# Reordering the MoE look-ahead gather and row copy in the last expert pair and the overflow units (PE and VectorE)

A Trainium2 kernel in raw Bass, reviewed for correctness before it was run.

## The reference

~~~python
import math
import jax, jax.numpy as jnp
from jax import lax
import numpy as np
D_MODEL = 1024
BATCH = 1
SEQ = 256
DEPTH = 2
HEAD_DIM = 64
ROPE_DIM = 16
ROPE_THETA = 500000.0
GRID_W = 64
NA_HEADS = 8
NA_WIN_R = 8
NA_WIN_C = 16
NA_QCOL_BLOCK = 16
NA_KCOL_SPAN = 32
DIFF_HEADS = 4
DIFF_V_DIM = 128
DIFF_Q_BLOCK = 128
DIL_PATTERNS = ((128, 1), (512, 4), (2048, 16))
DIL_HEADS_PER_GROUP = 4
DIL_HEADS = 12
DIL_Q_BLOCK = 64
A_W = 512
B_QK_W = 512
B_V_W = 512
C_W = 768
C_OUT_W = 256
N_BRANCH = 3
IN_W = 3 * A_W + 2 * B_QK_W + B_V_W + 3 * C_W + N_BRANCH * D_MODEL
N_GROUPS = 4
EXPERTS_PER_GROUP = 4
N_EXPERTS = 16
TOP_K = 2
D_FF_EXPERT = D_MODEL // 2
NORM_EPS = 1e-6
SUBLN_EPS = 1e-5
NEG_INF = -1e30
kernel_name = 'hybrid_na_diff_dilated_hmoe_encoder'
def rmsnorm(x, g, eps=NORM_EPS):
    xf = x.astype(jnp.float32)
    y = xf * lax.rsqrt(jnp.mean(xf * xf, axis=-1, keepdims=True) + eps)
    return (y * g.astype(jnp.float32)).astype(x.dtype)
def rope_tables(T):
    inv = 1.0 / (ROPE_THETA ** (jnp.arange(0, ROPE_DIM, 2, dtype=jnp.float32) / ROPE_DIM))
    ang = jnp.arange(T, dtype=jnp.float32)[:, None] * inv[None, :]
    return jnp.cos(ang), jnp.sin(ang)
def partial_rope(x, cos, sin):
    half = ROPE_DIM // 2
    xr = x[..., :ROPE_DIM].astype(jnp.float32)
    x1, x2 = xr[..., :half], xr[..., half:]
    c = cos[None, :, None, :]
    s = sin[None, :, None, :]
    rot = jnp.concatenate([x1 * c - x2 * s, x2 * c + x1 * s], axis=-1).astype(x.dtype)
    return jnp.concatenate([rot, x[..., ROPE_DIM:]], axis=-1)
def neighbourhood_attention(q, k, v, rpb):
    B, T, H, dh = q.shape
    rows = T // GRID_W
    wr = min(NA_WIN_R, rows)
    ncb = GRID_W // NA_QCOL_BLOCK
    def grid(t):
        return t.reshape(B, rows, GRID_W, H, dh).transpose(0, 3, 1, 2, 4)
    qg, kg, vg = grid(q), grid(k), grid(v)
    qc = np.arange(GRID_W).reshape(ncb, NA_QCOL_BLOCK)
    cs = np.clip(np.arange(ncb) * NA_QCOL_BLOCK - NA_WIN_C // 2, 0, GRID_W - NA_KCOL_SPAN)
    kc = cs[:, None] + np.arange(NA_KCOL_SPAN)[None, :]
    c0 = np.clip(qc - NA_WIN_C // 2, 0, GRID_W - NA_WIN_C)
    col_ok = (kc[:, None, :] >= c0[:, :, None]) & (kc[:, None, :] < c0[:, :, None] + NA_WIN_C)
    dc_idx = np.clip(kc[:, None, :] - qc[:, :, None] + NA_WIN_C - 1, 0, 2 * NA_WIN_C - 2)
    rpb_c = rpb[:, :, dc_idx]
    col_mask = jnp.asarray(col_ok)[None, None, :, :, None, :]
    kc_j = jnp.asarray(kc)
    scale = dh ** -0.5
    def one_row(r):
        r0 = jnp.clip(r - wr // 2, 0, rows - wr)
        q_r = lax.dynamic_index_in_dim(qg, r, axis=2, keepdims=False)
        k_b = lax.dynamic_slice_in_dim(kg, r0, wr, axis=2)[:, :, :, kc_j]
        v_b = lax.dynamic_slice_in_dim(vg, r0, wr, axis=2)[:, :, :, kc_j]
        q_r = q_r.reshape(B, H, ncb, NA_QCOL_BLOCK, dh)
        s = jnp.einsum('bhcqd,bhrckd->bhcqrk', q_r, k_b,
                       preferred_element_type=jnp.float32) * scale
        dr = r0 + jnp.arange(wr) - r + NA_WIN_R - 1
        bias = jnp.take(rpb_c, dr, axis=1).transpose(0, 2, 3, 1, 4)
        s = jnp.where(col_mask, s + bias.astype(jnp.float32)[None], NEG_INF)
        p = jax.nn.softmax(s.reshape(B, H, ncb, NA_QCOL_BLOCK, wr * NA_KCOL_SPAN), axis=-1)
        p = p.reshape(s.shape).astype(v.dtype)
        o = jnp.einsum('bhcqrk,bhrckd->bhcqd', p, v_b)
        return o.reshape(B, H, GRID_W, dh)
    out = lax.map(one_row, jnp.arange(rows))
    return out.transpose(1, 0, 3, 2, 4).reshape(B, T, H * dh)
def differential_attention(q, k, v, lam, lam_init, subln_g):
    B, T, H, _, dh = q.shape
    nb = T // DIFF_Q_BLOCK
    scale = dh ** -0.5
    qb = q.reshape(B, nb, DIFF_Q_BLOCK, H, 2, dh).transpose(1, 0, 3, 4, 2, 5)
    kt = k.transpose(0, 2, 3, 1, 4)
    vt = v.transpose(0, 2, 1, 3)
    def one_block(q_blk):
        s = jnp.einsum('bhcqd,bhckd->bhcqk', q_blk, kt,
                       preferred_element_type=jnp.float32) * scale
        p = jax.nn.softmax(s, axis=-1)
        a = p[:, :, 0] - lam * p[:, :, 1]
        return jnp.einsum('bhqk,bhkd->bhqd', a.astype(v.dtype), vt)
    o = lax.map(one_block, qb)
    o = o.transpose(1, 0, 3, 2, 4).reshape(B, T, H, 2 * dh)
    o = rmsnorm(o, subln_g, SUBLN_EPS) * (1.0 - lam_init)
    return o.reshape(B, T, H * 2 * dh)
def dilated_group(q, k, v, dil, radius):
    B, T, H, dh = q.shape
    L = T // dil
    nb = -(-L // DIL_Q_BLOCK)
    Lp = nb * DIL_Q_BLOCK
    kb = DIL_Q_BLOCK + 2 * radius
    def phase(t):
        return t.reshape(B, L, dil, H, dh).transpose(0, 2, 3, 1, 4)
    qp = jnp.pad(phase(q), ((0, 0), (0, 0), (0, 0), (0, Lp - L), (0, 0)))
    pad_k = ((0, 0), (0, 0), (0, 0), (radius, Lp - L + radius), (0, 0))
    kp = jnp.pad(phase(k), pad_k)
    vp = jnp.pad(phase(v), pad_k)
    idx = np.arange(nb)[:, None] * DIL_Q_BLOCK + np.arange(kb)[None, :]
    k_blk = kp[:, :, :, idx]
    v_blk = vp[:, :, :, idx]
    q_blk = qp.reshape(B, dil, H, nb, DIL_Q_BLOCK, dh)
    s = jnp.einsum('bphnqd,bphnkd->bphnqk', q_blk, k_blk,
                   preferred_element_type=jnp.float32) * (dh ** -0.5)
    key_pos = idx - radius
    q_pos = np.arange(Lp).reshape(nb, DIL_Q_BLOCK)
    rel = key_pos[:, None, :] - q_pos[:, :, None]
    ok = (np.abs(rel) <= radius) & (key_pos[:, None, :] >= 0) & (key_pos[:, None, :] < L)
    s = jnp.where(jnp.asarray(ok), s, NEG_INF)
    lse = jax.nn.logsumexp(s, axis=-1)
    p = jnp.exp(s - lse[..., None]).astype(v.dtype)
    o = jnp.einsum('bphnqk,bphnkd->bphnqd', p, v_blk)
    o = o.reshape(B, dil, H, Lp, dh)[:, :, :, :L].transpose(0, 3, 1, 2, 4).reshape(B, T, H, dh)
    lse = lse.reshape(B, dil, H, Lp)[:, :, :, :L].transpose(0, 3, 1, 2).reshape(B, T, H)
    return o, lse
def dilated_mixture(q, k, v):
    B, T = q.shape[0], q.shape[1]
    outs, lses = [], []
    for g, (window, dil) in enumerate(DIL_PATTERNS):
        sl = slice(g * DIL_HEADS_PER_GROUP, (g + 1) * DIL_HEADS_PER_GROUP)
        o, l = dilated_group(q[:, :, sl], k[:, :, sl], v[:, :, sl], dil, window // (2 * dil))
        outs.append(o)
        lses.append(l)
    o = jnp.stack(outs, axis=0)
    wts = jax.nn.softmax(jnp.stack(lses, axis=0), axis=0)
    y = jnp.sum(o * wts[..., None].astype(o.dtype), axis=0)
    return y.reshape(B, T, C_OUT_W)
def hybrid_mixer(xn, w_in, rpb, lq1, lk1, lq2, lk2, subln_g, w_pa, w_pb, w_pc, w_o, lam_init, cos, sin):
    B, T, _ = xn.shape
    proj = xn @ w_in
    widths = [A_W] * 3 + [B_QK_W] * 2 + [B_V_W] + [C_W] * 3 + [D_MODEL] * 2
    cuts = [int(c) for c in np.cumsum(widths)]
    qa, ka, va, qb, kb, vb, qc, kc, vc, ga, gb, gc = jnp.split(proj, cuts, axis=-1)
    def heads(t, h):
        return t.reshape(B, T, h, HEAD_DIM)
    ya = neighbourhood_attention(heads(qa, NA_HEADS), heads(ka, NA_HEADS), heads(va, NA_HEADS), rpb)
    qb = partial_rope(heads(qb, 2 * DIFF_HEADS), cos, sin).reshape(B, T, DIFF_HEADS, 2, HEAD_DIM)
    kb = partial_rope(heads(kb, 2 * DIFF_HEADS), cos, sin).reshape(B, T, DIFF_HEADS, 2, HEAD_DIM)
    vb = vb.reshape(B, T, DIFF_HEADS, DIFF_V_DIM)
    f32 = jnp.float32
    lam = (jnp.exp(jnp.sum(lq1.astype(f32) * lk1.astype(f32)))
           - jnp.exp(jnp.sum(lq2.astype(f32) * lk2.astype(f32))) + lam_init)
    yb = differential_attention(qb, kb, vb, lam, lam_init, subln_g)
    yc = dilated_mixture(partial_rope(heads(qc, DIL_HEADS), cos, sin),
                         partial_rope(heads(kc, DIL_HEADS), cos, sin),
                         heads(vc, DIL_HEADS))
    merged = (jax.nn.sigmoid(ga) * (ya @ w_pa) + jax.nn.sigmoid(gb) * (yb @ w_pb)
              + jax.nn.sigmoid(gc) * (yc @ w_pc))
    return merged @ w_o
def hierarchical_moe(xn, wg, bg, we, be, w1, w3, w2):
    B, T, D = xn.shape
    xf = xn.reshape(-1, D)
    N = xf.shape[0]
    g_logits = (xf @ wg).astype(jnp.float32) + bg.astype(jnp.float32)
    g_prob = jax.nn.softmax(g_logits, axis=-1)
    g_sel = jnp.argmax(g_logits, axis=-1)
    g_gate = jnp.take_along_axis(g_prob, g_sel[:, None], axis=-1)
    e_logits = ((xf @ we).astype(jnp.float32) + be.astype(jnp.float32)).reshape(N, N_GROUPS, EXPERTS_PER_GROUP)
    e_logits = jnp.take_along_axis(e_logits, g_sel[:, None, None], axis=1)[:, 0]
    top_v, top_i = lax.top_k(e_logits, TOP_K)
    top_w = jax.nn.softmax(top_v, axis=-1) * g_gate
    eid = g_sel[:, None] * EXPERTS_PER_GROUP + top_i
    combine = jnp.sum(jax.nn.one_hot(eid, N_EXPERTS, dtype=jnp.float32) * top_w[..., None], axis=1)
    combine = combine.astype(xf.dtype)
    out = jnp.zeros_like(xf)
    for e in range(N_EXPERTS):
        h = jax.nn.silu(xf @ w1[e]) * (xf @ w3[e])
        out = out + combine[:, e:e + 1] * (h @ w2[e])
    return out.reshape(B, T, D)
def setup_inputs(seed: int = 0) -> dict:
    key = jax.random.key(seed)
    ks = jax.random.split(key, 22)
    L = DEPTH
    def nrm(k, shape, scale):
        return jax.random.normal(k, shape, jnp.float32) * scale
    return {
        'x': nrm(ks[0], (BATCH, SEQ, D_MODEL), 1.0),
        'w_in': nrm(ks[1], (L, D_MODEL, IN_W), D_MODEL ** -0.5),
        'na_rpb': nrm(ks[2], (L, NA_HEADS, 2 * NA_WIN_R - 1, 2 * NA_WIN_C - 1), 0.02),
        'lam_q1': nrm(ks[3], (L, HEAD_DIM), 0.1),
        'lam_k1': nrm(ks[4], (L, HEAD_DIM), 0.1),
        'lam_q2': nrm(ks[5], (L, HEAD_DIM), 0.1),
        'lam_k2': nrm(ks[6], (L, HEAD_DIM), 0.1),
        'diff_subln': 1.0 + nrm(ks[7], (L, DIFF_V_DIM), 0.01),
        'w_pa': nrm(ks[8], (L, A_W, D_MODEL), A_W ** -0.5),
        'w_pb': nrm(ks[9], (L, B_V_W, D_MODEL), B_V_W ** -0.5),
        'w_pc': nrm(ks[10], (L, C_OUT_W, D_MODEL), C_OUT_W ** -0.5),
        'w_o': nrm(ks[11], (L, D_MODEL, D_MODEL), D_MODEL ** -0.5),
        'norm_mix': 1.0 + nrm(ks[12], (L, D_MODEL), 0.01),
        'norm_ffn': 1.0 + nrm(ks[13], (L, D_MODEL), 0.01),
        'router_group_w': nrm(ks[14], (L, D_MODEL, N_GROUPS), D_MODEL ** -0.5),
        'router_group_b': nrm(ks[15], (L, N_GROUPS), 0.01),
        'router_expert_w': nrm(ks[16], (L, D_MODEL, N_EXPERTS), D_MODEL ** -0.5),
        'router_expert_b': nrm(ks[17], (L, N_EXPERTS), 0.01),
        'w1': nrm(ks[18], (L, N_EXPERTS, D_MODEL, D_FF_EXPERT), D_MODEL ** -0.5),
        'w3': nrm(ks[19], (L, N_EXPERTS, D_MODEL, D_FF_EXPERT), D_MODEL ** -0.5),
        'w2': nrm(ks[20], (L, N_EXPERTS, D_FF_EXPERT, D_MODEL), D_FF_EXPERT ** -0.5),
        'norm_final': 1.0 + nrm(ks[21], (D_MODEL,), 0.01),
    }
def reference(x, w_in, na_rpb, lam_q1, lam_k1, lam_q2, lam_k2, diff_subln, w_pa, w_pb, w_pc, w_o,
              norm_mix, norm_ffn, router_group_w, router_group_b, router_expert_w, router_expert_b,
              w1, w3, w2, norm_final):
    T = x.shape[1]
    cos, sin = rope_tables(T)
    h = x
    for l in range(DEPTH):
        lam_init = 0.8 - 0.6 * math.exp(-0.3 * l)
        h = h + hybrid_mixer(rmsnorm(h, norm_mix[l]), w_in[l], na_rpb[l], lam_q1[l], lam_k1[l],
                             lam_q2[l], lam_k2[l], diff_subln[l], w_pa[l], w_pb[l], w_pc[l], w_o[l],
                             lam_init, cos, sin)
        h = h + hierarchical_moe(rmsnorm(h, norm_ffn[l]), router_group_w[l], router_group_b[l],
                                 router_expert_w[l], router_expert_b[l], w1[l], w3[l], w2[l])
    return rmsnorm(h, norm_final)
_drawn_inputs = setup_inputs
def setup_inputs(seed=0):
    import zlib
    import numpy as np
    out = dict(_drawn_inputs(seed))
    spreads = {}
    factors = {'na_rpb': 31.501,
     'diff_subln': 15.612,
     'router_group_b': 17.129,
     'router_expert_b': 23.678,
     'norm_final': 29.992,
     'norm_ffn': 4.941}
    for name, (base, spread) in spreads.items():
        noise = np.random.default_rng([zlib.crc32(name.encode()), seed]).standard_normal(out[name].shape)
        drawn = base * np.exp(spread * noise) if base else spread * noise
        out[name] = __import__('jax').numpy.asarray(drawn.astype(out[name].dtype))
    for name, factor in factors.items():
        out[name] = (out[name] * factor).astype(out[name].dtype)
    return out
~~~

## The kernel before

This version passed the check below.

Parts that the change does not touch are left out, as marked.

~~~python
import math
from contextlib import ExitStack
import numpy as np
import concourse.bass as bass
from concourse import mybir
F32 = mybir.dt.float32
F32R = mybir.dt.float32r
BF16 = mybir.dt.bfloat16
I32 = mybir.dt.int32
ALU = mybir.AluOpType
ACT = mybir.ActivationFunctionType
AX_X = mybir.AxisListType.X
P = 128
T = 256
TT = T // P
D = 1024
KD = D // P
DEPTH = 2
DH = 64
GRID_W = 64
A_HEADS = 8
B_HEADS = 4
C_GROUPS = 3
C_HEADS = 4
SCALE = DH ** -0.5
NEG = -1e30
NORM_EPS = 1e-6
SUBLN_EPS = 1e-5
N_EXP = 16
N_GRP = 4
PER_GRP = N_EXP // N_GRP
F_EXP = D // 2
KF = F_EXP // P
CAP = 64
FAR = 1000.0
PAIRS = N_EXP // 2
N_OVER = 8
SLOT = 4096
RING = 6
RPB = 15 * 31
RPB_C = 31
N_GAIN, N_SUBG, N_LAM, N_RB, N_WR, N_VEC, N_CUR = 0, 8, 9, 10, 30, 190, 194
N_LOADS = 10
C_IDENT, C_SWAP, C_COS, C_SIN = 0, 128, 256, 512
C_IOTA, C_W16, C_THR, C_EIDX, C_JROW, C_LINIT = 768, 896, 912, 944, 976, 984
C_KEEP = 988
C_TRI, C_IDB, C_ONE, C_MASKA = C_KEEP, C_KEEP + 128, C_KEEP + 256, C_KEEP + 384
C_MASKC = C_MASKA + 512
C_ALL = C_MASKC + C_GROUPS * TT * T
NB16 = C_ALL - C_KEEP
def constants():
# ... lines 52 to 74 left out
    c[:, C_THR:C_THR + 32] = np.tile([CAP, CAP + P], 16)
# ... lines 76 to 89 left out
ORDER = [("in", b) for b in range(10)] + [("pa", 0), ("in", 10), ("in", 11), ("in", 12), ("pb", 0), ("in", 13),
         ("in", 14), ("pc", 0), ("in", 15), ("in", 16)] + [("wo", s) for s in range(4)]
AT = {w: n for n, w in enumerate(ORDER)}
SLOT_OF = [0, 1, 2, 3, 0, 1, 2, 3, 0, 1, 2, 3, 0, 1, 3, 0, 1, 2, 0, 1, 3, 0, 1, 2]
USES = [SLOT_OF.count(i) for i in range(RING)]
MISSED = [1, 1, 1, 0, 0, 0]
NTH = [SLOT_OF[:n].count(i) for n, i in enumerate(SLOT_OF)]
BEFORE = [max((m for m in range(n) if SLOT_OF[m] == i), default=None) for n, i in enumerate(SLOT_OF)]
LAST_USE = [max((n for n, j in enumerate(SLOT_OF) if j == i), default=None) for i in range(RING)]
assert DEPTH <= 4 and len(ORDER) == len(SLOT_OF) and USES[4] == USES[5] == 0
UNITS = []
# ... lines 101 to 109 left out
FIRSTS = [sum(x[1] != "v2" for x in UNITS[:n + 1]) for n in range(len(UNITS))]
GATE0 = UNITS.index(("A", "gate", 0, 10, 2))
N_UNITS = len(UNITS)
N_SPLIT = N_UNITS + 4
ROPE = [u for u, x in enumerate(UNITS) if x[0] in "BC" and x[1] in "qk"]
LAST_UNIT = {b: max(u for u, x in enumerate(UNITS) if x[3] == b) for b in range(17)}
# ... lines 116 to 157 left out
TIMELINE = timeline()
N_SCORE = A_HEADS + 2 * B_HEADS + C_GROUPS * C_HEADS
N_TURN = A_HEADS + B_HEADS + C_GROUPS * C_HEADS
# ... lines 161 to 166 left out
BIAS_IN = 4 * 8 * 16
N_MAX = A_HEADS + 2 * B_HEADS + C_HEADS
def pv_no(br, n):
    return {"A": n, "B": 4 + n, "C": 8 + n}[br]
def build(nc, x, w_in, na_rpb, lam_q1, lam_k1, lam_q2, lam_k2, diff_subln, w_pa, w_pb, w_pc, w_o,
          norm_mix, norm_ffn, router_group_w, router_group_b, router_expert_w, router_expert_b,
          w1, w3, w2, norm_final, consts, out):
    with ExitStack() as ctx:
        def sb(name, cols, dt=F32):
            return ctx.enter_context(nc.sbuf_tensor(name, [P, cols], dt))
        def sem(name):
            return ctx.enter_context(nc.semaphore(name))
# ... lines 179 to 285 left out
        copies = nc.dram_tensor("copies", (GRID_W, DEPTH * A_HEADS * RPB), F32).ap()
        bank = [ctx.enter_context(nc.psum_tensor(f"bank{i}", [P, 512], F32)) for i in range(8)]
# ... lines 288 to 296 left out
        S = {n: sem(n) for n in names}
# ... lines 298 to 321 left out
        def _(sp):
# ... lines 323 to 340 left out
            def wait_free(n, l):
# ... lines 342 to 346 left out
                else:
                    sp.wait_ge(S["branch_pe"], l * 12 + {"pa": 4, "pb": 8, "pc": 12}[kind])
            def bias_loads(l, pair):
                for hh in range(2):
                    for r in range(4):
# ... lines 352 to 374 left out
            sp.dma_start(gains1[:, :].rearrange("p (l c) -> p l c", l=DEPTH), norm_mix.rearrange("l (c p) -> p l c", p=P),
                         allow_slow_non_contiguous=True).then_inc(S["gains_in"], 16)
            sp.dma_start(cf[:, :], consts[:, 0:C_KEEP]).then_inc(S["cf_in"], 16)
            for n in range(4):
# ... lines 379 to 448 left out
        def _(pool):
# ... lines 450 to 452 left out
            def small_loads(l):
                def get(dst, src):
                    pool.dma_start(dst, src, allow_slow_non_contiguous=True).then_inc(S["small_in"], 16)
                def row(a):
                    return a[bass.ds(l, 1), :].rearrange("l n -> (l n)")
# ... lines 458 to 465 left out
                get(w[:, :, 4:20], router_expert_w[bass.ds(l, 1)].rearrange("l (k p) e -> p (l k) e", p=P))
            def add_mask(pair):
                b = biasA[pair].rearrange("p h t k -> p h (t k)")
                nc.gpsimd.tensor_tensor(b, b, maskA.unsqueeze(1).broadcast_to([P, 2, TT * T]),
# ... lines 470 to 472 left out
            with pool.Fori(0, DEPTH) as l:
                for kind, br, n in TIMELINE:
                    if kind == "unit" and n == 0:
# ... lines 476 to 478 left out
                        for pair in range(3):
                            add_mask(pair)
                    if kind == "unit" and n == 9:
                        pool.wait_ge(S["bias_in"], l * BIAS_IN + BIAS_IN)
                        add_mask(3)
# ... lines 484 to 504 left out
        def _(pe):
            units = pe.alloc_register("pe_units")
            pe.reg_mov(units, 0)
            def arrived(n, l):
                i = SLOT_OF[n]
                pe.wait_ge(landed[i], (l * (USES[i] - MISSED[i]) + pe.snap(units) + NTH[n] + 1) * 16)
            def turn_x(l):
                pe.wait_ge(S["xh_v"], l * 2 + 2)
# ... lines 513 to 519 left out
            with pe.Fori(0, DEPTH) as l:
                turn_x(l)
                for kind, br, n in TIMELINE:
                    if kind == "unit":
                        _, role, i, b, t0 = UNITS[n]
                        if role == "v":
# ... lines 526 to 531 left out
                        for at, (c, half, ks) in enumerate(passes):
# ... lines 533 to 536 left out
                            else:
# ... lines 538 to 540 left out
                                elif at == 0 and n >= 2:
                                    pe.wait_ge(S["unit_s"], l * N_UNITS + n - 1)
                            new = half not in arrived_halves
                            arrived_halves.add(half)
                            if new:
                                pe.wait_ge(S["hi_s"], l * (2 * N_SPLIT) + 2 * n + half + 1)
                            first = not (role == "v" and i == 1) and ks[0] == 0
                            done = not (role == "v" and i == 0) and ks[-1] == (3 if role == "v" else KD - 1)
                            w_h, w_l = part_of(w_hi, n, half), part_of(w_lo, n, half)
                            for low in range(2):
                                if low and new:
                                    pe.wait_ge(S["lo_v"], l * (2 * N_SPLIT) + 2 * n + half + 1)
                                for k in ks:
                                    if n == 0 and at == 0 and not low:
                                        pe.wait_ge(S["x_lo_v"], l * KD + k + 1)
                                    for w, x_ in ((w_l, xn_hi3),) if low else ((w_h, xn_hi3), (w_h, xn_lo3)):
# ... lines 557 to 571 left out
                    elif kind == "swap":
                        i = ROPE.index(n)
                        pe.wait_ge(S["unit_s"], l * N_UNITS + n + 1)
                        if i > 0:
                            pe.wait_ge(S["rope_v"], l * len(ROPE) + i)
                        pe.matmul(bank[6][:, :], swap, pre[:, n % 2, :], start=True, stop=True).then_inc(S["swap_pe"], 1)
                    elif kind == "lambda":
                        pe.wait_ge(S["lam_v"], l + 1)
                        pe.wait_ge(S["turn_v"], l * N_TURN + A_HEADS)
                        pe.matmul(bank[5][:, 0:2], msq[0:DH, :], lam_pr[0:DH, :], start=True,
                                  stop=True).then_inc(S["lam_pe"], 1)
                    elif kind == "score":
                        if br == "C" and n == 0:
                            pe.wait_ge(S["cb_in"], 16)
                        for part in range({"A": 1, "B": 2, "C": 3}[br]):
                            no = score_no(br, n, part)
                            if br == "A":
                                tile, m, o = n // 2, n % 2, bank[2 + n % 2]
# ... lines 590 to 600 left out
                            else:
# ... lines 602 to 608 left out
                                for tt in range(TT):
                                    pe.matmul(o[:, tt * T:tt * T + T], identb, maskC[:, part, tt, :],
                                              start=True, stop=False, skip_group_check=True)
                                    last = pe.matmul(o[:, tt * T:tt * T + T], q_of[br][:, tile, m, tt * P:tt * P + P],
                                                     k_of[br][:, tile, :], start=False, stop=True, skip_group_check=True)
                            if br != "C":
                                for tt in range(TT):
                                    last = pe.matmul(o[:, tt * T:tt * T + T], q_of[br][:, tile, m, tt * P:tt * P + P],
                                                     k_of[br][:, tile, :], start=True, stop=True)
                            last.then_inc(S["score_pe"], 1)
                    elif kind == "turn":
                        for part in range(C_GROUPS if br == "C" else 1):
                            no = turn_no(br, n, part)
                            slot_p = {"A": n % 4, "B": 2 * (n % 2), "C": part}[br]
                            o = {"A": bank[4 + n % 2], "B": bank[5], "C": bank[5 + part % 2]}[br]
                            pe.wait_ge(S["prob_v"], l * N_TURN + no + 1)
                            if br == "A" and n >= 2:
                                pe.wait_ge(S["turn_v"], l * N_TURN + no - 1)
                            elif br == "B":
                                pe.wait_ge(S["turn_v"], l * N_TURN + no)
                                if n == 0:
                                    pe.wait_ge(S["lam_s"], l + 1)
                            elif br == "C":
                                pe.wait_ge(S["turn_v"], l * N_TURN + no - (1 if part == 2 or part == 1 else 0))
                            for kt in range(TT):
                                for tt in range(TT):
# ... lines 635 to 674 left out
                    elif kind == "ms":
                        o = bank[7 if n % 2 == 0 else 4]
                        pe.wait_ge(S["msq_s"], l * B_HEADS + n + 1)
                        at = T - n // 2 * T
                        pe.matmul(o[:, at:at + T], msq[:, :], square[:, n % 2, :], start=True, stop=True,
                                  skip_group_check=True).then_inc(S["ms_pe"], 1)
                    elif kind == "branch":
                        w_at = AT[{"A": "pa", "B": "pb", "C": "pc"}[br], 0]
# ... lines 683 to 701 left out
                    elif kind == "out":
# ... lines 703 to 707 left out
                        for tt in range(TT):
                            o = bank[n % 2][:, tt * 256:tt * 256 + 256]
                            for half in range(2):
# ... lines 711 to 713 left out
                                for k in range(4 * half, 4 * half + 4):
# ... lines 715 to 717 left out
                                    for m in (m_hi3, m_lo3):
                                        pe.matmul(o, m[:, k, tt * P:tt * P + P], w_h[:, k - 4 * half, :],
                                                  start=(k == 0 and m is m_hi3), stop=False)
                                if tt == 0:
                                    pe.wait_ge(S["lo_v"], l * (2 * N_SPLIT) + 2 * u + half + 1)
                                for k in range(4 * half, 4 * half + 4):
                                    last = pe.matmul(o, m_hi3[:, k, tt * P:tt * P + P], w_l[:, k - 4 * half, :],
                                                     start=False, stop=(k == KD - 1))
                        last.then_inc(S["out_pe"], 1)
                    elif kind == "turn_h":
# ... lines 728 to 741 left out
                pe.wait_ge(S["asg_v"], l + 1)
                pe.matmul(bank[5][:, 0:16], tri, asg[:, 0, :], start=True, stop=True)
                pe.matmul(bank[5][:, 16:32], oneb, asg[:, 0, :], start=True, stop=False, skip_group_check=True)
                pe.matmul(bank[5][:, 16:32], tri, asg[:, 1, :], start=False, stop=True, skip_group_check=True)
                pe.matmul(bank[5][:, 32:48], oneb, asg[:, 0, :], start=True, stop=False, skip_group_check=True)
                pe.matmul(bank[5][:, 32:48], oneb, asg[:, 1, :], start=False, stop=True,
                          skip_group_check=True).then_inc(S["rank_pe"], 1)
                def gather(g, b, first=False):
                    if b == 0:
                        pe.wait_ge(S["m_sel_v"], g + 1)
# ... lines 752 to 759 left out
                    last.then_inc(S["m_xt"], 1)
                def landed_unit(which, r, l, no):
                    for i in range(2):
                        n = 2 * which + i
                        if no == 1 and MISSED[n]:
                            pe.wait_ge(landed_early[n], (l + 1) * 16)
                        else:
                            passed = MISSED[n] if no else 0
                            pe.wait_ge(landed[n], (l * (USES[n] - MISSED[n]) + r + USES[n] - passed + 1) * 16)
                def hidden(r, l, pair, no):
                    pe.wait_ge(S["m_xgT_v"], r * 2 + l * 2 + 2)
                    if no == 0:
                        pe.wait_ge(S["pos_v"], l + 1)
                    else:
                        pe.wait_ge(S["m_hid_v"], r)
                    for which in range(2):
                        landed_unit(which, r, l, no)
                        o = bank[4 + which]
                        if pair:
                            w = [ring_view(2 * which + i, KD, F_EXP) for i in range(2)]
                            for i in range(2):
                                if no == 1 and MISSED[2 * which + i]:
                                    w[i] = early[2 * which + i][:, :].rearrange("p (k n) -> p k n", k=KD)
                            for k in range(KD):
                                for i in range(2):
                                    last = pe.matmul(o[i * CAP:i * CAP + CAP, :], xgT[:, k, i * CAP:i * CAP + CAP],
                                                     w[i][:, k, :], start=(k == 0), stop=(k == KD - 1))
                        else:
                            w = [ring_view(2 * which + i, KD // 2, F_EXP) for i in range(2)]
                            for k in range(KD):
                                last = pe.matmul(o[:, :], xgT[:, k, :], w[k // 4][:, k % 4, :],
                                                 start=(k == 0), stop=(k == KD - 1))
                        last.then_inc(S["m_h"], 1)
                def turn_hidden(r, l, first=False):
                    pe.wait_ge(S["m_hid_v"], r + 1)
                    if not first:
                        pe.wait_ge(S["m_add_v"], r * 4)
                    for f in range(KF):
                        last = pe.transpose(bank[2][:, f * P:f * P + P], hid[:, f * P:f * P + P], ident)
                    last.then_inc(S["m_ht"], 1)
                    pe.wait_ge(S["m_selg_v"], r + l + 1)
                    for tt in range(TT):
                        last = pe.transpose(bank[3][:, tt * P:tt * P + P], selg[:, tt, :], ident)
                    last.then_inc(S["m_st"], 1)
                def expert_out(r, l, pair, first=False):
                    landed_unit(2, r, l, 2)
                    pe.wait_ge(S["m_hT_s"], r + 1)
                    if not first:
                        pe.wait_ge(S["m_y_s"], r)
                        pe.wait_ge(S["m_y_v"], r)
                    for dh in range(2):
                        for f in range(KF):
                            if pair:
                                for i in range(2):
                                    last = pe.matmul(bank[6 + dh][i * CAP:i * CAP + CAP, :], hT[:, f, i * CAP:i * CAP + CAP],
                                                     ring_view(4 + i, KF, D)[:, f, dh * 512:dh * 512 + 512],
                                                     start=(f == 0), stop=(f == KF - 1))
                            else:
                                last = pe.matmul(bank[6 + dh][:, :], hT[:, f, :],
                                                 ring_view(4 + f // 2, KF // 2, D)[:, f % 2, dh * 512:dh * 512 + 512],
                                                 start=(f == 0), stop=(f == KF - 1))
                        last.then_inc(S["m_y"], 1)
                def scatter(r):
                    pe.wait_ge(S["m_selT_s"], r + 1)
                    for dh in range(2):
                        pe.wait_ge(S["m_y_v" if dh else "m_y_s"], r + 1)
                        for tt in range(TT):
                            if dh:
                                pe.wait_ge(S["m_add_v"], r * 4 + tt + 1)
                            pe.matmul(bank[2 + tt][:, :], selT[:, tt * P:tt * P + P], y_e[:, dh * 512:dh * 512 + 512],
                                      start=True, stop=True).then_inc(S["m_sc"], 1)
                def unit(r, l, pair, no):
                    hidden(r, l, pair, no)
                    gather(r + l + 1, 0)
                    turn_hidden(r, l, no == 0)
                    gather(r + l + 1, 1)
                    expert_out(r, l, pair, no == 0)
                    scatter(r)
                g = pe.snap(units) + l
                for b in range(2):
                    gather(g, b, first=True)
                for no in range(2):
                    unit(pe.snap(units), l, True, no)
                    pe.reg_add(units, units, 1)
                with pe.Fori(2, PAIRS):
                    unit(pe.snap(units), l, True, 2)
                    pe.reg_add(units, units, 1)
                pe.wait_ge(S["over_v"], l + 1)
                pe.sem_inc(S["list_seen"], 1)
                n_over = pe.value_load(nexp[0:1, 0:1], min_val=0, max_val=N_OVER - 1)
                with pe.If(n_over > 0):
                    with pe.Fori(0, n_over):
                        unit(pe.snap(units), l, False, 2)
                        pe.reg_add(units, units, 1)
        @block.scalar
        def _(act):
            units = act.alloc_register("act_units")
            act.reg_mov(units, 0)
            def squares(n_done):
                for tt in range(TT):
                    last = nc.scalar.activation(xh3[:, tt, :], h3[:, tt, :], ACT.Square,
                                                accum_out=ss[:, tt:tt + 1])
                last.then_inc(S["sq"], 1)
                act.wait_ge(S["sq"], n_done + 1)
                nc.scalar.activation(std, ss, ACT.Sqrt, bias=eps1, scale=1.0 / D).then_inc(S["std_s"], 1)
            def split_hi(n, half, l):
                at = AT["in", UNITS[n][3]] if n < N_UNITS else AT["wo", n - N_UNITS]
                i = SLOT_OF[at]
                if half == 0 and (n == 0 or n >= N_UNITS or UNITS[n][3] != UNITS[n - 1][3]):
                    act.wait_ge(landed[i], (l * (USES[i] - MISSED[i]) + act.snap(units) + NTH[at] + 1) * 16)
                if n - 2 >= N_UNITS:
                    act.wait_ge(S["out_pe"], l * 4 + n - 2 - N_UNITS + 1)
                elif n >= 2 and half == 0 and UNITS[n - 2][1] != "v2":
                    act.wait_ge(S["half_pe"], l * (N_UNITS - 1) + FIRSTS[n - 2])
                elif n >= 2:
                    act.wait_ge(S["unit_pe"], l * N_UNITS + n - 1)
                nc.scalar.activation(part_of(w_hi, n, half), weights_of(n, half), ACT.Copy).then_inc(S["hi_s"], 1)
            def load_table(f):
                nc.scalar.activation(unused, eps1, f)
            act.wait_ge(S["setup_v"], 4)
            load_table(ACT.Sqrt)
            act.wait_ge(S["x_in"], 16)
            squares(0)
            with act.Fori(0, DEPTH) as l:
                split_hi(0, 0, l)
                split_hi(0, 1, l)
                act.wait_ge(S["gain1_v"], l + 1)
                for c in range(KD):
                    if c % 2 == 0:
                        act.wait_ge(S["turned"], l * 4 + c // 2 + 1)
                    nc.scalar.activation(xn_hi3[:, c, :], bank[2 + c // 2][:, (c % 2) * T:(c % 2) * T + T], ACT.Copy,
                                         scale=gain1[:, c:c + 1]).then_inc(S["x_hi_s"], 1)
                split_hi(1, 0, l)
                split_hi(1, 1, l)
                for kind, br, n in TIMELINE:
                    if kind == "unit":
                        _, role, i, b, t0 = UNITS[n]
                        o = bank[1] if role == "gate" else bank[n % 2]
                        split_hi(n + 2, 0, l)
                        if role not in ("v", "gate") or i == 0 and role == "v":
                            split_hi(n + 2, 1, l)
                        if role == "v" and i == 0:
# ... lines 902 to 946 left out
                    elif kind == "score":
                        for part in range({"A": 1, "B": 2, "C": 3}[br]):
                            no = score_no(br, n, part)
                            act.wait_ge(S["max_v"], l * N_MAX + max_no(br, n, part) + 1)
                            if br == "A":
# ... lines 952 to 1029 left out
                def y_out(r):
                    act.wait_ge(S["m_y"], r * 2 + 1)
                    nc.scalar.activation(y_e[:, 0:512], bank[6][:, :], ACT.Copy).then_inc(S["m_y_s"], 1)
                def unit(r):
                    gate(r)
                    turned_out(r)
                    y_out(r)
                with act.Fori(0, PAIRS):
                    unit(act.snap(units))
                    act.reg_add(units, units, 1)
                act.wait_ge(S["over_v"], l + 1)
                act.sem_inc(S["list_seen"], 1)
                n_over = act.value_load(nexp[0:1, 0:1], min_val=0, max_val=N_OVER - 1)
                with act.If(n_over > 0):
                    with act.Fori(0, n_over):
                        unit(act.snap(units))
                        act.reg_add(units, units, 1)
                load_table(ACT.Sqrt)
                act.wait_ge(S["m_add_v"], act.snap(units) * 4)
                squares(l + 1)
            act.wait_ge(S["final_v"], 1)
# ... lines 1051 to 1053 left out
        def _(dve):
# ... lines 1055 to 1063 left out
            def begin():
                base[0] = dve.snap(steps)
            def chained():
                if link[0]:
                    dve.reg_add(steps, steps, link[0])
                link[0] = 0
            V = nc.vector
# ... lines 1071 to 1082 left out
            with dve.Fori(0, DEPTH) as l:
# ... lines 1084 to 1101 left out
                for kind, br, n in TIMELINE:
                    if kind == "unit":
                        split_lo(n + 2, l)
                    elif kind == "m_parts":
# ... lines 1106 to 1135 left out
                    elif kind == "score" and br == "A":
# ... lines 1137 to 1145 left out
                        dve.wait_ge(S["scoreA_v"], l * A_HEADS + n + 1)
                        V.tensor_reduce(nmx[:, s, :], prob[:, s, :, :], AX_X, ALU.max, negate=True).then_inc(S["max_v"], 1)
                    elif kind == "score":
                        for part in range({"B": 2, "C": 3}[br]):
# ... lines 1150 to 1152 left out
                            if br == "B":
                                chain(V.tensor_reduce(raw[:, s, :], o, AX_X, ALU.max, negate=True))
                                V.tensor_scalar(nmx[:, s, :], raw[:, s, :], SCALE, None, ALU.mult).then_inc(S["max_v"], 1)
                            else:
                                chain(V.tensor_reduce(mxc[:, :, part:part + 1], o, AX_X, ALU.max))
                        if br == "C":
                            chain(V.tensor_reduce(raw[:, s, :], mxc, AX_X, ALU.max, negate=True))
                            V.tensor_scalar(nmx[:, s, :], raw[:, s, :], SCALE, None, ALU.mult).then_inc(S["max_v"], 1)
                    elif kind == "soft":
# ... lines 1162 to 1192 left out
                    elif kind == "turn":
                        for part in range(C_GROUPS if br == "C" else 1):
                            no = turn_no(br, n, part)
                            o = {"A": bank[4 + n % 2], "B": bank[5], "C": bank[5 + part % 2]}[br]
                            s = part if br == "C" else n % 4
                            dve.wait_ge(S["turn_pe"], l * N_TURN + no + 1)
                            if br == "A" and n >= 4:
                                dve.wait_ge(S["pv_pe"], l * 12 + (n - 4) // 2 + 1)
# ... lines 1201 to 1266 left out
                V.tensor_tensor(asg, e16[1], e16[2], ALU.add).then_inc(S["asg_v"], 1)
                g = dve.snap(units) + l
                dve.wait_ge(S["asg_v"], l + 1)
                V.tensor_tensor(s2[2], s2[7], s2[6], ALU.subtract).then_inc(S["rd_v"], 1)
# ... lines 1271 to 1280 left out
                    for i in range(2):
                        for tt in range(TT):
                            last = V.tensor_scalar(sel[:, tt, i * CAP:i * CAP + CAP], iota64,
                                                   one(pos, tt, e0 + i), None, ALU.is_equal)
                    last.then_inc(S["m_sel_v"], 1)
                def select_gated(e0):
                    for i in range(2):
                        for tt in range(TT):
                            last = V.tensor_scalar(selg[:, tt, i * CAP:i * CAP + CAP], iota64,
                                                   one(pos, tt, e0 + i), one(gat, tt, e0 + i),
                                                   ALU.is_equal, ALU.mult)
                    last.then_inc(S["m_selg_v"], 1)
                def select_extra(j):
                    for tt in range(TT):
                        last = V.tensor_scalar(sel[:, tt, :], iota, one(pos_o, tt, j), None, ALU.is_equal)
                    last.then_inc(S["m_sel_v"], 1)
                def select_extra_gated(j):
                    for tt in range(TT):
                        last = V.tensor_scalar(selg[:, tt, :], iota, one(pos_o, tt, j), one(gat_o, tt, j),
                                               ALU.is_equal, ALU.mult)
                    last.then_inc(S["m_selg_v"], 1)
                def rows_out(g):
                    for b in range(2):
                        dve.wait_ge(S["m_xt"], g * 2 + b + 1)
                        V.tensor_tensor(xgT[:, 4 * b:4 * b + 4, :], bank[b][:, :].rearrange("p (c s) -> p c s", c=4),
                                        bc(gain2[:, 4 * b:4 * b + 4].unsqueeze(2), [P, 4, P]),
                                        ALU.mult).then_inc(S["m_xgT_v"], 1)
                def hidden(r):
                    dve.wait_ge(S["m_sig_s"], r + 1)
                    chain(V.tensor_tensor(sig, bank[4][:, :], sig, ALU.mult))
                    dve.wait_ge(S["m_h"], r * 2 + 2)
                    V.tensor_tensor(hid, bank[5][:, :], sig, ALU.mult).then_inc(S["m_hid_v"], 1)
                def y_out(r):
                    dve.wait_ge(S["m_y"], r * 2 + 2)
                    V.tensor_copy(y_e[:, 512:1024], bank[7][:, :]).then_inc(S["m_y_v"], 1)
                def add(r):
                    for dh in range(2):
                        for tt in range(TT):
                            dve.wait_ge(S["m_sc"], r * 4 + dh * 2 + tt + 1)
                            hs = h3[:, tt, dh * 512:dh * 512 + 512]
                            V.tensor_tensor(hs, bank[2 + tt][:, :], hs, ALU.add).then_inc(S["m_add_v"], 1)
                def unit(r, extra, n):
                    dve.wait_ge(S["m_xt"], r * 2 + l * 2 + 2)
                    (select_extra if extra else select)(n)
                    hidden(r)
                    rows_out(r + l + 1)
                    y_out(r)
                    dve.wait_ge(S["m_st"], r + 1)
                    (select_extra_gated if extra else select_gated)(n)
                    add(r)
                    chained()
                select(0)
                dve.wait_ge(S["rexp_s"], l * 2 + 1)
                chain(V.tensor_reduce(s2[8], g4b, AX_X, ALU.add))
                chain(V.reciprocal(s2[8], s2[8]))
                dve.wait_ge(S["rexp_s"], l * 2 + 2)
                chain(V.tensor_scalar(s2[9], s2[3], 1.0, None, ALU.add))
                chain(V.reciprocal(s2[9], s2[9]))
                chain(V.tensor_tensor(s2[9], s2[9], s2[8], ALU.mult))
                chain(V.tensor_tensor(s2[3], s2[3], s2[9], ALU.mult))
                chain(V.tensor_tensor(gat, e16[1], col(s2[9], 16), ALU.mult))
                chain(V.tensor_tensor(e16[3], e16[2], col(s2[3], 16), ALU.mult))
                chain(V.tensor_tensor(gat, gat, e16[3], ALU.add))
                select_gated(0)
                rows_out(g)
                thr = cf[:, C_THR:C_THR + 32]
                by2 = lambda a: a.rearrange("p (e c) -> p e c", c=2)
                chain(V.tensor_tensor(by2(exist), bc(cnt.unsqueeze(2), [P, 16, 2]), by2(thr), ALU.is_gt))
                chain(V.tensor_tensor_scan(cum, exist, zero32, 0.0, ALU.add, ALU.add))
                row = lambda a: bc(a.unsqueeze(1), [P, N_OVER, 32])
                jrow = cf[:, C_JROW:C_JROW + N_OVER]
                chain(V.tensor_tensor(over_a, row(cum), bc(jrow.unsqueeze(2), [P, N_OVER, 32]), ALU.is_equal))
                chain(V.tensor_tensor(over_a, over_a, row(exist), ALU.mult))
                for src, dst in ((pos, pos_o), (gat, gat_o)):
                    for tt in range(TT):
                        wide = src[:, tt, :].unsqueeze(1).unsqueeze(3).broadcast_to([P, N_OVER, 16, 2])
                        by4 = lambda a: a.rearrange("p j (e c) -> p j e c", c=2)
                        chain(V.tensor_tensor(by4(over_b), by4(over_a), wide, ALU.mult))
                        chain(V.tensor_reduce(dst[:, tt, :], over_b, AX_X, ALU.add))
                chain(V.tensor_tensor(over_b, over_a, row(thr), ALU.mult))
                chain(V.tensor_reduce(eid_o, over_b, AX_X, ALU.add))
                for tt in range(TT):
                    chain(V.tensor_tensor(pos_o[:, tt, :], pos_o[:, tt, :], eid_o, ALU.subtract))
                chain(V.tensor_tensor(over_b, over_a, row(cf[:, C_EIDX:C_EIDX + 32]), ALU.mult))
                chain(V.tensor_reduce(eid_o, over_b, AX_X, ALU.add))
                chain(V.tensor_copy(nexp[:, 1:1 + N_OVER], eid_o))
                V.tensor_copy(nexp[:, 0:1], cum[:, 31:32]).then_inc(S["over_v"], 1)
                chained()
                for p in range(2):
                    begin()
                    unit(dve.snap(units), False, p * 2 + 2)
                    dve.reg_add(units, units, 1)
                V.memset(zone_q1[:, :], 0.0).then_inc(S["zero_q1"], 1)
                V.memset(zone_q2[:, :], 0.0).then_inc(S["zero_q2"], 1)
                with dve.Fori(2, PAIRS - 1) as p:
                    begin()
                    unit(dve.snap(units), False, p * 2 + 2)
                    dve.reg_add(units, units, 1)
                begin()
                dve.wait_ge(S["over_v"], l + 1)
                dve.sem_inc(S["list_seen"], 1)
                unit(dve.snap(units), True, 0)
                dve.reg_add(units, units, 1)
                n_over = dve.value_load(nexp[0:1, 0:1], min_val=0, max_val=N_OVER - 1)
                with dve.If(n_over > 0):
                    with dve.Fori(0, n_over) as j:
                        begin()
                        unit(dve.snap(units), True, j + 1)
                        dve.reg_add(units, units, 1)
            begin()
            dve.wait_ge(S["fin_in"], 16)
# ... lines 1392 to 1396 left out
_INS = ["x", "w_in", "na_rpb", "lam_q1", "lam_k1", "lam_q2", "lam_k2", "diff_subln", "w_pa", "w_pb", "w_pc", "w_o",
        "norm_mix", "norm_ffn", "router_group_w", "router_group_b", "router_expert_w", "router_expert_b",
        "w1", "w3", "w2", "norm_final"]
def kernel(**inputs):
    import concourse.bacc as bacc
    from concourse.bass_utils import run_bass_kernel_spmd
    nc = bacc.Bacc("TRN2", target_bir_lowering=False, num_devices=1)
    arrays = {f"in_{n}": np.ascontiguousarray(inputs[n]) for n in _INS}
    arrays["in_consts"] = constants()
    args = [nc.dram_tensor(n, a.shape, mybir.dt.from_np(a.dtype), kind="ExternalInput").ap() for n, a in arrays.items()]
    out = nc.dram_tensor("out", (1, T, D), F32, kind="ExternalOutput").ap()
# ... lines 1408 to 1410 left out
~~~

## The change

Each MoE unit gathers the token rows of the following unit ahead of time. For the last expert pair and the overflow units, that following unit is an overflow entry that often does not exist. The change moves this look-ahead gather on PE, and the matching `rows_out` on VectorE, behind the unit's own scatter and add. The residual update, and ACT's squares for the next layer's norm that wait on it, then no longer sit behind speculative work. Ordinary pairs keep the overlapped order, and the last pair is peeled out of PE's loop.

~~~diff
--- before.py
+++ after.py
@@ -827,30 +827,37 @@
                             if dh:
                                 pe.wait_ge(S["m_add_v"], r * 4 + tt + 1)
                             pe.matmul(bank[2 + tt][:, :], selT[:, tt * P:tt * P + P], y_e[:, dh * 512:dh * 512 + 512],
                                       start=True, stop=True).then_inc(S["m_sc"], 1)
-                def unit(r, l, pair, no):
+                def unit(r, l, pair, no, last=False):
                     hidden(r, l, pair, no)
-                    gather(r + l + 1, 0)
+                    if not last:
+                        gather(r + l + 1, 0)
                     turn_hidden(r, l, no == 0)
-                    gather(r + l + 1, 1)
+                    if not last:
+                        gather(r + l + 1, 1)
                     expert_out(r, l, pair, no == 0)
                     scatter(r)
+                    if last:
+                        for b in range(2):
+                            gather(r + l + 1, b)
                 g = pe.snap(units) + l
                 for b in range(2):
                     gather(g, b, first=True)
                 for no in range(2):
                     unit(pe.snap(units), l, True, no)
                     pe.reg_add(units, units, 1)
-                with pe.Fori(2, PAIRS):
+                with pe.Fori(2, PAIRS - 1):
                     unit(pe.snap(units), l, True, 2)
                     pe.reg_add(units, units, 1)
+                unit(pe.snap(units), l, True, 2, last=True)
+                pe.reg_add(units, units, 1)
                 pe.wait_ge(S["over_v"], l + 1)
                 pe.sem_inc(S["list_seen"], 1)
                 n_over = pe.value_load(nexp[0:1, 0:1], min_val=0, max_val=N_OVER - 1)
                 with pe.If(n_over > 0):
                     with pe.Fori(0, n_over):
-                        unit(pe.snap(units), l, False, 2)
+                        unit(pe.snap(units), l, False, 2, last=True)
                         pe.reg_add(units, units, 1)
         @block.scalar
         def _(act):
             units = act.alloc_register("act_units")
@@ -1322,13 +1329,16 @@
                 def unit(r, extra, n):
                     dve.wait_ge(S["m_xt"], r * 2 + l * 2 + 2)
                     (select_extra if extra else select)(n)
                     hidden(r)
-                    rows_out(r + l + 1)
+                    if not extra:
+                        rows_out(r + l + 1)
                     y_out(r)
                     dve.wait_ge(S["m_st"], r + 1)
                     (select_extra_gated if extra else select_gated)(n)
                     add(r)
+                    if extra:
+                        rows_out(r + l + 1)
                     chained()
                 select(0)
                 dve.wait_ge(S["rexp_s"], l * 2 + 1)
                 chain(V.tensor_reduce(s2[8], g4b, AX_X, ALU.add))
~~~

## The check

The check is the build for the chip, then a run in the instruction-level simulator with its race detector on. The run must end, and the outputs must be finite and agree with the reference within bounds. The ways it can end:

A. it passes
B. a data race: two accesses to the same memory (SBUF, PSUM or DRAM) that nothing orders, a PSUM bank conflict among them
C. a semaphore race: a wait that different increments can meet, or an increment or clear that is not ordered with a wait and can change what the wait sees
D. deadlock or hang: instructions wait on each other for ever, whether the build finds the cycle, the simulator stops, or the run times out
E. NaN or inf turns up in an output or on the way
F. wrong values: finite, but they differ from the reference by more than the check allows
G. a read of memory that was never written or still holds another tile's data, or an access out of bounds
H. the build refuses the kernel: no space, an operand or instruction that the hardware rules do not allow, or a check of the builder such as low-precision accumulation
I. the chip stops the program with an error

## The review, before the run

**Pairing of units.** PE runs units 0 and 1, then `pe.Fori(2, PAIRS - 1)` for units 2 to 6, then unit 7 with `last=True`, then `n_over` units with `last=True`. VectorE runs two units, then `dve.Fori(2, PAIRS - 1)`, then `unit(..., True, 0)`, then `n_over` extras. So `last` on PE coincides with `extra` on VectorE on every trip, and `units` still grows by 8 + n_over per layer. Safe.

**Counts.** Each unit still adds 2 to `m_xt`, 2 to `m_xgT_v`, 1 to `m_sel_v`, 4 to `m_sc` and 4 to `m_add_v`. `hidden` waits `m_xgT_v >= r*2 + l*2 + 2`. Each layer adds one extra pair from its first gather, so the value is unchanged. Safe.

**Deadlock.** In a late unit PE does hidden, turn, expert_out, scatter, gather. VectorE does select, hidden, y_out, gated select, add, rows_out. Scatter needs `m_y_v` and the first adds, and VectorE reaches both before `rows_out`. The gather needs `m_sel_v`, which was raised at the start of the unit. No cycle.

**sel.** The next write of `sel` follows a wait on `m_xt`, in `unit` or, across layers, in `rows_out`. Safe.

**xgT.** `rows_out(r + l + 1)` comes after VectorE's `hidden`, which waits `m_h >= r*2 + 2`. PE has therefore finished reading the old rows. Safe.

**Banks 0 and 1.** A gather follows PE's `hidden(r)`, whose `m_xgT_v` wait covers the previous `rows_out`. In the next layer PE starts at `pe.wait_ge(S["xh_v"], l * 2 + 2)`. VectorE appears to raise that after `rows_out` in its in-order stream. Safe.

**Banks 2 and 3.** Scatter, add and the next `turn_hidden` keep their waits, and the moved gather does not touch these banks. Safe.

**The gather's source: least trust.** The body of `gather` is left out. `sel` is a 0/1 matrix and `rows_out` applies only `gain2`, so the gathered operand must already be normalised tokens. It cannot be `h3`, because `add` changes `h3` while look-ahead gathers run. The natural operand is `xh3`.

ACT ends every layer with `act.wait_ge(S["m_add_v"], act.snap(units) * 4)` and then `squares(l + 1)`. That function writes `xh3[:, tt, :]` as the discarded output of `ACT.Square`.

Before the change both gathers preceded `scatter(r)` in PE order. The fourth add waits on the last scatter, so `m_add_v` at units*4 proved that every gather had finished reading `xh3`.

After the change the final unit's two gathers are issued after that scatter. With n_over = 0 in the first layer, units is 8 and ACT is released at `m_add_v` = 32. That value depends on `m_sc` = 32, which PE posts before either gather. The signal that follows the gathers is `m_xt`, consumed by VectorE's `rows_out`. That now comes after `add`, and nothing passes it to ACT before `squares`.

So PE's read of `xh3` and ACT's write of `xh3` are unordered at the end of each layer. They also overlap in time. The gather fills two full banks from both token tiles, while ACT waits only for the last adds. As the architecture overview of the Trainium skill puts it, the engines run in parallel and only semaphores order them.

The rows gathered there are never consumed, so the output would still be right. A race detector reports the access pair regardless. A wait by ACT on the last `m_xt` or `m_xgT_v` would close it.

**Secondary doubt.** `gain2` is now read after the last add. If the Pool's reload for the next layer is gated on `m_add_v`, that is a second unordered pair. The wait is not shown.

**Numerics, shapes, build.** No operand, dtype or tile changes, and one unit body is unrolled. The only way to a pass is that the gather reads a buffer other than `xh3`.

Chances: A 0.19, B 0.74, C 0.01, D 0.02, E 0.01, F 0.01, G 0.01, H 0.01, I 0.00.
Forecast: B

## The result

The version failed with a data race.

~~~text
RaceCondition: Single-core race (core 0)
WRITE(xh) without proper synchronization with prior op READ(xh) which is PE instruction #2647, but this WRITE is only synchronized with PE instructions through #2646.
Prior Instruction I-4277 :  PE Matmult wait:S[m_xgT_v]>=R[PE_tmp_4274] out=[dt.float32@bank0_set:[[512, 128], [1, 128]]] in=[dt.float32@zone_y_set+768:[[1536, 128], [1, 128]], dt.float32@xh_set:[[2048, 128], [1, 128]]] start_tensor_calc=True stop_tensor_calc=False tile_size=(128, 128) tile_position=(0, 0) 
Current Instruction I-5294 : ACT Activation wait:S[m_add_v]>=R[Activation_tmp_5291] out=[dt.float32@xh_set:[[2048, 128], [1, 1024]], dt.float32@sm_set:[[640, 128], [1, 1]]] in=[dt.float32@h_set:[[2048, 128], [1, 1024]], 0, 1, 0] func=ActivationFunctionType.Square 
~~~

## The repair

A later version passed the same check. Against the failing version:

~~~diff
--- before.py
+++ after.py
@@ -858,19 +858,19 @@
                     with pe.Fori(0, n_over):
                         unit(pe.snap(units), l, False, 2, last=True)
                         pe.reg_add(units, units, 1)
         @block.scalar
         def _(act):
             units = act.alloc_register("act_units")
             act.reg_mov(units, 0)
             def squares(n_done):
                 for tt in range(TT):
-                    last = nc.scalar.activation(xh3[:, tt, :], h3[:, tt, :], ACT.Square,
+                    last = nc.scalar.activation(zone_t[:, tt * D:tt * D + D], h3[:, tt, :], ACT.Square,
                                                 accum_out=ss[:, tt:tt + 1])
                 last.then_inc(S["sq"], 1)
                 act.wait_ge(S["sq"], n_done + 1)
                 nc.scalar.activation(std, ss, ACT.Sqrt, bias=eps1, scale=1.0 / D).then_inc(S["std_s"], 1)
             def split_hi(n, half, l):
                 at = AT["in", UNITS[n][3]] if n < N_UNITS else AT["wo", n - N_UNITS]
                 i = SLOT_OF[at]
                 if half == 0 and (n == 0 or n >= N_UNITS or UNITS[n][3] != UNITS[n - 1][3]):
                     act.wait_ge(landed[i], (l * (USES[i] - MISSED[i]) + act.snap(units) + NTH[at] + 1) * 16)
~~~

## Why

The fault is a lost ordering between PE's reads of `xh` in the last look-ahead gather and ACT's next write of `xh`.

At the end of each layer ACT runs `act.wait_ge(S["m_add_v"], act.snap(units) * 4)` and then `squares(l + 1)`. In the failing version that function uses `xh3[:, tt, :]` as the output of `ACT.Square`. Only `accum_out=ss[:, tt:tt + 1]` is wanted, because `std` is computed from `ss`. The squares themselves are a throw-away product, but they are still a write to `xh`.

Before the change, the wait on `m_add_v` covered every gather by two routes. On PE, `gather(r + l + 1, 0)` and `gather(r + l + 1, 1)` stood before `scatter(r)`, and the last add waits for `m_sc` at r*4 + 4, which the last scatter matmul raises. On VectorE, `rows_out(r + l + 1)` waited for both `m_xt` increments of that gather and stood before `add(r)`.

The change cuts both routes at once. With `last=True`, PE issues both gathers after `scatter(r)`. With `extra`, VectorE runs `rows_out` after `add(r)`. The end of a layer with n_over overflow units then goes as follows:

1. PE issues the last scatter matmul, and `m_sc` reaches 4 × units.
2. VectorE does the fourth add of that unit, and `m_add_v` reaches 4 × units. With n_over = 0 in the first layer this is 32.
3. ACT's wait is met, and it may write `xh`.
4. PE issues the gathers after step 1, and nothing places them before step 3.

The message fits this. The prior instruction is a PE matmul into `bank0` that reads `xh`, with `start_tensor_calc=True` and `stop_tensor_calc=False`, as the first matmul of an accumulation over the two token tiles would have. The current one is an ACT `Square` that waits on `m_add_v` and writes the first 1024 columns of `xh`. The detector finds ACT synchronized with PE through #2646, one short of that matmul at #2647.

The repair changes one line. `squares` now writes its discarded output to `zone_t[:, tt * D:tt * D + D]`. This is a cure and not a silencing, because this write by ACT to `xh` no longer exists and its value was never used. The late gathers stay where they are, and ACT may still start as soon as the last add is done. The same line also serves `squares(0)`, which waits on `x_in` and had no part in the fault.

The next writer of `xh` is in lines left out. If it is VectorE, as the semaphore `xh_v` suggests, it follows `rows_out`, and so `m_xt`, in VectorE's own order. The declaration and the other lines that name `zone_t` are not printed either. Only the passing run speaks for the new scratch place: the detector reported no collision there.

Letting ACT wait for the last `m_xt` or `m_xgT_v` before `squares` should also order the pair, but would put the look-ahead gather back in front of ACT's squares (not run).

Counting PE's instructions up to #2647 gives n_over = 1 in the first layer of the failing run. The gather reported belongs to the overflow unit, not to the peeled eighth unit.

## On a chip

The two accesses would be unordered on a chip too: the Trainium skill's architecture overview says the engines run in parallel, order only through semaphores, and that unsynchronized concurrent access to the same memory is a real hazard. By the code the output would probably not suffer, since the next layer's first `hidden` needs two further `m_xgT_v` increments (units*2 + 4 against the units*2 + 2 that the first layer raised) and so uses freshly gathered rows. No chip run is shown.

## The review in hindsight

The review named both the letter and the mechanism. The deciding step was to ask what `m_add_v` had proved before the change: "`m_add_v` at units*4 proved that every gather had finished reading `xh3`". It then looked for another signal from the moved gathers to ACT and found none.

It inferred that `gather` reads `xh3` from what is printed: `add` changes `h3`, and `rows_out` applies only the gain. The tool's `xh_set` operand confirms this.

One sentence claims more than was shown. "They also overlap in time" does not follow from the code. ACT waits for the last add while PE is already free to gather, so the gather may finish first. A race needs only the missing order. The second doubt, about `gain2`, is not borne out: the repaired version passed without touching it.

## What to carry to other kernels

When work is moved behind a signalling instruction, list every wait on that signal, on every engine, and ask which earlier accesses it was covering through program order. Here `m_add_v` counted adds, yet it also stood for "the gathers have read `xh`" until they moved behind the scatter and `rows_out` moved behind the add. Count throw-away outputs, such as the elementwise result of an activation kept only for its accumulator, as real writes to the buffer they land in. Speculative reads whose results are dropped still need an order against the next writer.
